# Reordering of the Vector engine's work on the first index-query block and the index key at the start of the sparse-attention layer

A Trainium2 kernel in raw Bass, reviewed for correctness before it was run.

## The reference

~~~python
import math
import jax, jax.numpy as jnp
from jax import lax
import numpy as np
D_MODEL = 2048
BATCH = 1
SEQ = 256
DEPTH = 2
N_MIXERS = 2
N_HEADS = 16
HEAD_DIM = D_MODEL // N_HEADS
DSA_KV_HEADS = 4
DSA_GROUP = N_HEADS // DSA_KV_HEADS
IDX_HEADS = 16
IDX_DIM = 128
TOPK_MAX = 256
Q_BLOCK = 128
D_FF = 5632
CONV_WIDTH = 3
ROPE_THETA = 10000.0
NORM_EPS = 1e-6
N_A_LAYERS = (DEPTH + 1) // 2
N_B_LAYERS = DEPTH // 2
DSA_Q_COLS = N_HEADS * HEAD_DIM
DSA_KV_COLS = DSA_KV_HEADS * HEAD_DIM
DSA_QI_COLS = IDX_HEADS * IDX_DIM
DSA_KI_COLS = IDX_DIM
DSA_WI_COLS = IDX_HEADS
DSA_IN_COLS = DSA_Q_COLS + 2 * DSA_KV_COLS + DSA_QI_COLS + DSA_KI_COLS + DSA_WI_COLS
kernel_name = "hybrid_stickbreaking_dsa_convffn"
def _rmsnorm(x, g):
    xf = x.astype(jnp.float32)
    y = xf * lax.rsqrt(jnp.mean(xf * xf, axis=-1, keepdims=True) + NORM_EPS)
    return (y * g.astype(jnp.float32)).astype(x.dtype)
def _rope_tables(seq_len, dim):
    inv_freq = 1.0 / (ROPE_THETA ** (jnp.arange(0, dim, 2, dtype=jnp.float32) / dim))
    ang = jnp.arange(seq_len, dtype=jnp.float32)[:, None] * inv_freq[None, :]
    return jnp.cos(ang), jnp.sin(ang)
def _rope(x, cos, sin):
    half = x.shape[-1] // 2
    shp = (x.shape[1],) + (1,) * (x.ndim - 3) + (half,)
    c = cos.reshape(shp).astype(x.dtype)
    s = sin.reshape(shp).astype(x.dtype)
    x1, x2 = x[..., :half], x[..., half:]
    return jnp.concatenate([x1 * c - x2 * s, x2 * c + x1 * s], axis=-1)
def _stick_breaking_attention(h, w_qkv, w_o):
    B, S, _ = h.shape
    qkv = (h @ w_qkv).reshape(B, S, 3, N_HEADS, HEAD_DIM)
    q = qkv[:, :, 0].transpose(0, 2, 1, 3)
    k = qkv[:, :, 1].transpose(0, 2, 1, 3)
    v = qkv[:, :, 2].transpose(0, 2, 1, 3)
    nb = S // Q_BLOCK
    q_blocks = q.reshape(B, N_HEADS, nb, Q_BLOCK, HEAD_DIM).transpose(2, 0, 1, 3, 4)
    s_pos = jnp.arange(S)
    scale = 1.0 / math.sqrt(HEAD_DIM)
    def one_block(args):
        qb, bi = args
        t_pos = bi * Q_BLOCK + jnp.arange(Q_BLOCK)
        z = jnp.einsum('bhtd,bhsd->bhts', qb, k).astype(jnp.float32) * scale
        mask = (s_pos[None, :] < t_pos[:, None])[None, None]
        neg_log_1m_beta = jnp.where(mask, jax.nn.softplus(z), 0.0)
        between = lax.cumsum(neg_log_1m_beta, axis=3, reverse=True) - neg_log_1m_beta
        log_a = jax.nn.log_sigmoid(z) - between
        a = jnp.where(mask, jnp.exp(log_a), 0.0)
        return jnp.einsum('bhts,bhsd->bhtd', a.astype(v.dtype), v)
    out = lax.map(one_block, (q_blocks, jnp.arange(nb)))
    out = out.transpose(1, 0, 3, 2, 4).reshape(B, S, N_HEADS * HEAD_DIM)
    return out @ w_o
def _dsa_attention(h, w_in, q_norm_g, k_norm_g, ik_norm_g, w_o):
    B, S, _ = h.shape
    proj = h @ w_in
    o0 = DSA_Q_COLS
    o1 = o0 + DSA_KV_COLS
    o2 = o1 + DSA_KV_COLS
    o3 = o2 + DSA_QI_COLS
    o4 = o3 + DSA_KI_COLS
    q = proj[..., :o0].reshape(B, S, N_HEADS, HEAD_DIM)
    k = proj[..., o0:o1].reshape(B, S, DSA_KV_HEADS, HEAD_DIM)
    v = proj[..., o1:o2].reshape(B, S, DSA_KV_HEADS, HEAD_DIM)
    qi = proj[..., o2:o3].reshape(B, S, IDX_HEADS, IDX_DIM)
    ki = proj[..., o3:o4]
    wi = proj[..., o4:]
    cos, sin = _rope_tables(S, HEAD_DIM)
    q = _rope(_rmsnorm(q, q_norm_g), cos, sin)
    k = _rope(_rmsnorm(k, k_norm_g), cos, sin)
    cos_i, sin_i = _rope_tables(S, IDX_DIM)
    qi = _rope(qi, cos_i, sin_i)
    ki = _rope(_rmsnorm(ki, ik_norm_g), cos_i, sin_i)
    topk = min(TOPK_MAX, S // 4)
    nb = S // Q_BLOCK
    q_b = q.reshape(B, nb, Q_BLOCK, N_HEADS, HEAD_DIM).swapaxes(0, 1)
    qi_b = qi.reshape(B, nb, Q_BLOCK, IDX_HEADS, IDX_DIM).swapaxes(0, 1)
    wi_b = wi.reshape(B, nb, Q_BLOCK, IDX_HEADS).swapaxes(0, 1)
    s_pos = jnp.arange(S)
    b_idx = jnp.arange(B)[:, None, None]
    idx_scale = 1.0 / math.sqrt(IDX_DIM)
    head_w_scale = 1.0 / math.sqrt(IDX_HEADS)
    attn_scale = 1.0 / math.sqrt(HEAD_DIM)
    def one_block(args):
        qb, qib, wib, bi = args
        t_pos = bi * Q_BLOCK + jnp.arange(Q_BLOCK)
        logits = jnp.einsum('bthe,bse->bths', qib, ki).astype(jnp.float32) * idx_scale
        score = jnp.einsum('bths,bth->bts', jax.nn.relu(logits),
                           wib.astype(jnp.float32)) * head_w_scale
        admissible = (s_pos[None, :] <= t_pos[:, None])[None]
        score = jnp.where(admissible, score, -jnp.inf)
        _, sel = lax.top_k(score, topk)
        k_sel = k[b_idx, sel]
        v_sel = v[b_idx, sel]
        valid = sel <= t_pos[None, :, None]
        qg = qb.reshape(B, Q_BLOCK, DSA_KV_HEADS, DSA_GROUP, HEAD_DIM)
        s = jnp.einsum('btgrd,btkgd->btgrk', qg, k_sel).astype(jnp.float32) * attn_scale
        s = jnp.where(valid[:, :, None, None, :], s, -jnp.inf)
        p = jax.nn.softmax(s, axis=-1)
        o = jnp.einsum('btgrk,btkgd->btgrd', p.astype(v.dtype), v_sel)
        return o.reshape(B, Q_BLOCK, N_HEADS * HEAD_DIM)
    out = lax.map(one_block, (q_b, qi_b, wi_b, jnp.arange(nb)))
    out = out.swapaxes(0, 1).reshape(B, S, N_HEADS * HEAD_DIM)
    return out @ w_o
def _conv_ffn(h, w_up, conv_w, conv_b, w_down):
    u = h @ w_up
    S = u.shape[1]
    up = jnp.pad(u, ((0, 0), (CONV_WIDTH - 1, 0), (0, 0)))
    c = conv_b
    for j in range(CONV_WIDTH):
        c = c + up[:, j:j + S] * conv_w[j]
    gate, val = jnp.split(c, 2, axis=-1)
    return (jax.nn.silu(gate) * val) @ w_down
def setup_inputs(seed: int = 0) -> dict:
    key = jax.random.key(seed)
    ks = jax.random.split(key, 16)
    f32 = jnp.float32
    def nrm(k, shape, fan_in):
        return jax.random.normal(k, shape, f32) * (fan_in ** -0.5)
    def gain(k, shape):
        return 1.0 + 0.02 * jax.random.normal(k, shape, f32)
    return {
        "x": jax.random.normal(ks[0], (BATCH, SEQ, D_MODEL), f32),
        "attn_norm_g": gain(ks[1], (DEPTH, D_MODEL)),
        "ffn_norm_g": gain(ks[2], (DEPTH, D_MODEL)),
        "sb_w_qkv": nrm(ks[3], (N_A_LAYERS, D_MODEL, 3 * N_HEADS * HEAD_DIM), D_MODEL),
        "sb_w_o": nrm(ks[4], (N_A_LAYERS, N_HEADS * HEAD_DIM, D_MODEL), N_HEADS * HEAD_DIM),
        "dsa_w_in": nrm(ks[5], (N_B_LAYERS, D_MODEL, DSA_IN_COLS), D_MODEL),
        "dsa_q_norm_g": gain(ks[6], (N_B_LAYERS, HEAD_DIM)),
        "dsa_k_norm_g": gain(ks[7], (N_B_LAYERS, HEAD_DIM)),
        "dsa_ik_norm_g": gain(ks[8], (N_B_LAYERS, IDX_DIM)),
        "dsa_w_o": nrm(ks[9], (N_B_LAYERS, N_HEADS * HEAD_DIM, D_MODEL), N_HEADS * HEAD_DIM),
        "ffn_w_up": nrm(ks[10], (DEPTH, D_MODEL, 2 * D_FF), D_MODEL),
        "ffn_conv_w": nrm(ks[11], (DEPTH, CONV_WIDTH, 2 * D_FF), CONV_WIDTH),
        "ffn_conv_b": 0.01 * jax.random.normal(ks[12], (DEPTH, 2 * D_FF), f32),
        "ffn_w_down": nrm(ks[13], (DEPTH, D_FF, D_MODEL), D_FF),
    }
def reference(x, attn_norm_g, ffn_norm_g, sb_w_qkv, sb_w_o, dsa_w_in, dsa_q_norm_g,
              dsa_k_norm_g, dsa_ik_norm_g, dsa_w_o, ffn_w_up, ffn_conv_w, ffn_conv_b,
              ffn_w_down):
    for i in range(DEPTH):
        h = _rmsnorm(x, attn_norm_g[i])
        j = i // N_MIXERS
        if i % N_MIXERS == 0:
            mix = _stick_breaking_attention(h, sb_w_qkv[j], sb_w_o[j])
        else:
            mix = _dsa_attention(h, dsa_w_in[j], dsa_q_norm_g[j], dsa_k_norm_g[j],
                                 dsa_ik_norm_g[j], dsa_w_o[j])
        x = x + mix
        h = _rmsnorm(x, ffn_norm_g[i])
        x = x + _conv_ffn(h, ffn_w_up[i], ffn_conv_w[i], ffn_conv_b[i], ffn_w_down[i])
    return x
_drawn_inputs = setup_inputs
def setup_inputs(seed=0):
    import zlib
    import numpy as np
    out = dict(_drawn_inputs(seed))
    spreads = {}
    factors = {'dsa_q_norm_g': 8.0, 'dsa_k_norm_g': 8.0, 'dsa_ik_norm_g': 3.512, 'ffn_conv_b': 3.808}
    for name, (base, spread) in spreads.items():
        noise = np.random.default_rng([zlib.crc32(name.encode()), seed]).standard_normal(out[name].shape)
        drawn = base * np.exp(spread * noise) if base else spread * noise
        out[name] = __import__('jax').numpy.asarray(drawn.astype(out[name].dtype))
    for name, factor in factors.items():
        out[name] = (out[name] * factor).astype(out[name].dtype)
    return out
~~~

## The kernel before

This version passed the check below.

Parts that the change does not touch are left out, as marked.

~~~python
from contextlib import ExitStack
import numpy as np
import concourse.bass as bass
from concourse import mybir
F32 = mybir.dt.float32
F32R = mybir.dt.float32r
ALU = mybir.AluOpType
ACT = mybir.ActivationFunctionType
AX = mybir.AxisListType
P = 128
D = 2048
T = 256
KT = D // P
FF = 5632
FT = FF // P
NH = 16
PAIRS = NH // 2
KVH = 4
TOPK = min(256, T // 4)
TI = TOPK
TOPK_STEPS = 2 * (2 + 2 * (TOPK // 8) - 1 + 8)
EPS = 1e-6
ATT_SCALE = float(P) ** -0.5
WI_SCALE = float(P) ** -0.5 * float(NH) ** -0.5
BIG = 1e30
PIECE = 1024
HALF = PIECE // 2
RING = 4
QKV0 = PAIRS * 12
DUOS = (PAIRS - 2) // 2
L0_LAST = QKV0 - 12
WO = 4 * 8
UPG = FF // 512
UP = UPG * 16
DN = 4 * (FT // 2)
# ... lines 36 to 42 left out
BASE_WO = (QKV0, L1_Q + 4 * PAIRS)
NPIECES = BASE_WO[1] + WO + UP + DN
GROUPS = 4 + 2 * UPG + 4
V_GAIN = 0
V_CONV = 4 * KT
V_DSA = V_CONV + 2 * UPG * 32
NV = V_DSA + 3
C_TRI, C_ONE, C_AVG, C_ID, C_SBM, C_CM, C_COS, C_SIN = 0, 128, 256, 384, 512, 640, 1024, 1280
NC = 1536
ZN = 2 * (T + P)
Z1 = 2 * T
def build(nc, x_in, w_all, vecs_in, consts_in, out):
    with ExitStack() as ctx:
        def sb(name, shape, dt=F32, to=ctx):
            return to.enter_context(nc.sbuf_tensor(name, shape, dt))
        def sem(name):
            return ctx.enter_context(nc.semaphore(name))
        psum = ctx.enter_context(nc.psum_tensor("psum", [P, 8, 512], F32))
# ... lines 61 to 152 left out
        ms_ready, ln_ready, rsn_ready = sem("ms_ready"), sem("ln_ready"), sem("rsn_ready")
        terms, roped, qr_ready = sem("terms"), sem("roped"), sem("qr_ready")
        lg_ready, rl_ready, sc_half, sc_ready = sem("lg_ready"), sem("rl_ready"), sem("sc_half"), sem("sc_ready")
        topk_s, early_zero = sem("topk_step"), sem("early_zero")
# ... lines 157 to 165 left out
        THREE = ((0, 0), (0, 1), (1, 0))
# ... lines 167 to 209 left out
        def _(act):
# ... lines 211 to 466 left out
            def evac_index(B, bank0, last_piece):
                act.wait_ge(piece_used, last_piece + 1)
                if not (isinstance(B, int) and B == 0):
                    act.wait_ge(qr_ready, B)
                n = T - TI
                act.copy(tu[:, :, TI:T], psum[:, bank0:bank0 + 2, n:2 * n]).then_inc(rb_copied, 1)
            def evac(B, bank0, nh, last_piece, nb, u=tu):
                act.wait_ge(piece_used, last_piece + 1)
                if u is tu:
                    act.wait_ge(qr_ready, B)
                act.copy(u[:, 0:nh, :], psum[:, bank0:bank0 + nh, T:2 * T]).then_inc(rb_copied, 1)
                if nb is not None:
# ... lines 479 to 587 left out
        def _(dve):
# ... lines 589 to 689 left out
            def k_low(j):
                dve.wait_ge(k_hi, j + 1)
                dve.tensor_tensor(k_hl[:, :, 1, :], k0[:, :, :], f32(k_hl[:, :, 0, :]), ALU.subtract).then_inc(k_ready, 1)
            def softplus_sum(j):
                dve.wait_ge(l_ready, j + 1)
                dve.scalar_tensor_tensor(out=sp[:, :], in0=z_all, scalar=0.0, in1=az[:, :],
                                         op0=ALU.max, op1=ALU.add).then_inc(sp_sum, 1)
            def softplus_low(j):
                dve.wait_ge(sp_hi, j + 1)
                dve.tensor_tensor(sp_hl[:, 1, :], sp[:, :], f32(sp_hl[:, 0, :]), ALU.subtract).then_inc(sp_ready, 1)
            def v_low(n, places):
                dve.wait_ge(v_hi, n + 1)
                for st in range(2):
                    off, src = places[st]
                    last = dve.scalar_tensor_tensor(out=v_hl[:, st, 1, off:512], in0=src, scalar=rs[:, T + st:T + st + 1],
                                                    in1=f32(v_hl[:, st, 0, off:512]), op0=ALU.mult, op1=ALU.subtract)
                last.then_inc(v_ready, 1)
            def l0_before(e, p):
                if e == 0:
                    k_low(p)
                if e == 3:
                    softplus_sum(p)
                    softplus_low(p)
                if e == 5:
                    l0_aw_lo(p)
                if e == 7:
                    l0_out(p)
            def l0_first():
                for e in range(12):
                    split(e + RING)
                    if e == 1:
                        norm(0, 3)
                    if e in (3, 4):
                        early_sums(e - 2)
                    if e == 5:
                        early_sums(3)
                        fold(0)
                    if e == 6:
                        q_add(0, 0)
                    if e == 8:
                        recip(0)
                        dve.wait_ge(rs_ready, 1)
                        dve.tensor_scalar(rsq[:, :], rs[:, 0:T], ATT_SCALE, None, ALU.mult).then_inc(rsq_ready, 1)
                        dve.wait_ge(rsq_ready, 1)
                        q_scale(0)
                        k_add(0, 2)
                    if e == 9:
                        q_low(0)
                    if e == 11:
                        v_low(0, [(T, psum[:, 4, st * T:(st + 1) * T]) for st in range(2)])
            def l0_two(i):
                c0, a = 12, 2 * i + 1
                for e in range(24):
                    split(c0 + e + RING, i, 24)
                    l0_before(e, a - 1)
                    if e == 3:
                        q_add(a, 0)
                    if e == 4:
                        q_scale(a)
                    if e == 6:
                        q_low(a)
                    if e == 7:
                        k_add(a, 2)
                    if e == 8:
                        k_low(a)
                    if e == 11:
                        softplus_sum(a)
                        softplus_low(a)
                    if e == 13:
                        l0_aw_lo(a)
                    if e == 15:
                        v_low(i + 1, [(0, psum[:, 4, :]), (0, psum[:, 0, :])])
                    if e == 17:
                        l0_out(a)
                    if e == 19:
                        q_add(a + 1, 1)
                        q_scale(a + 1)
                    if e == 21:
                        q_low(a + 1)
                    if e == 23:
                        k_add(a + 1, 3)
            def l0_last():
                j = PAIRS - 1
                for e in range(12):
                    split(L0_LAST + e + RING)
                    l0_before(e, j - 1)
                    if e == 3:
                        q_add(j, 0)
                    if e == 4:
                        q_scale(j)
                    if e == 6:
                        q_low(j)
                    if e == 7:
                        k_add(j, 2)
                    if e == 8:
                        k_low(j)
                    if e == 11:
                        softplus_sum(j)
                        softplus_low(j)
                        v_low(DUOS + 1, [(T, psum[:, 4, st * T:(st + 1) * T]) for st in range(2)])
            l0_first()
            with dve.Fori(0, DUOS) as i:
                l0_two(i)
            l0_last()
            def l0_tail(e):
                if e == 1:
                    l0_aw_lo(PAIRS - 1)
                if e == 3:
                    l0_out(PAIRS - 1)
            out_groups(BASE_WO[0], 8, 1, 0, l0_tail)
            def conv_scalars(layer, i, val, k, j):
                return vecs[:, bass.ds(V_CONV + layer * UPG * 32 + times(i, 32) + val * 16 + k * 4 + j, 1)]
            def up_slot(layer, i, e):
                val = int(e >= 15)
                u = 2 * UPG * layer + 2 * i + val
                f = UPG * layer + i
                if e in (7, 15):
                    dve.wait_ge(ub_copied, u + 1)
                    dve.tensor_tensor(part[:, :, :], psum[:, 4 * val:4 * val + 4, 0:T], part[:, :, :], ALU.add).then_inc(acc_free, 1)
                    dve.wait_ge(acc_free, GROUPS * layer + 4 + 2 * i + val + 1)
                    dve.tensor_tensor(upad[:, :, 2:T + 2], part[:, :, :], over_heads(rs[:, 0:T], 4), ALU.mult).then_inc(up_scaled, 1)
                if e in (9, 17):
                    dve.wait_ge(tap0, u + 1)
                    for j, done in ((1, tap1), (2, tap2)):
                        for k in range(4):
                            last = dve.scalar_tensor_tensor(out=conv[:, k, :], in0=upad[:, k, j:j + T], scalar=conv_scalars(layer, i, val, k, j),
                                                            in1=conv[:, k, :], op0=ALU.mult, op1=ALU.add)
                        last.then_inc(done, 1)
                        dve.wait_ge(done, u + 1)
                if e == 18:
                    dve.wait_ge(silu_ready, f + 1)
                    dve.tensor_tensor(gates[:, :, :], gates[:, :, :], conv[:, :, :], ALU.mult).then_inc(gated, 1)
                if e == 20:
                    dve.wait_ge(h_hi, f + 1)
                    dst = hid[:, bass.ds(4 * i, 4), :]
                    dve.tensor_tensor(dst[:, :, T:2 * T], gates[:, :, :], f32(dst[:, :, 0:T]), ALU.subtract).then_inc(h_ready, 1)
            def mlp_layer(layer):
                base = BASE_WO[layer] + WO
                m = 1 + 2 * layer
                if layer == 0:
                    dve.wait_ge(pads_zero, 1)
                    dve.wait_ge(vecs_in_s, 16)
                for e in range(7):
                    if e == 1:
                        norm(m, 3)
                    split(base + e + RING)
                    if e == 4:
                        recip(m)
                        dve.wait_ge(rs_ready, m + 1)
                with dve.Fori(0, UPG) as i:
                    for e in range(7, 23):
                        split(base + e + RING, i, 16)
                        up_slot(layer, i, e)
                out_groups(base + UP, FT // 2, 2 + 2 * layer, 7)
            mlp_layer(0)
            def evac_index(B, bank0):
                n = T - TI
                dve.wait_ge(rb_copied, B + 1)
                dve.tensor_tensor(tu[:, :, TI:T], psum[:, bank0:bank0 + 2, 0:n], tu[:, :, TI:T], ALU.add).then_inc(rb_sum, 1)
            def evac(B, bank0, nh, nb, u=tu):
                dve.wait_ge(rb_copied, B + 1)
                dve.tensor_tensor(u[:, 0:nh, :], psum[:, bank0:bank0 + nh, 0:T], u[:, 0:nh, :], ALU.add).then_inc(rb_sum, 1)
                dve.wait_ge(rb_sum, B + 1)
                dve.tensor_tensor(u[:, 0:nh, :], u[:, 0:nh, :], over_heads(rs[:, 0:T], nh), ALU.mult).then_inc(rb_u, 1)
            def rope_index(B, after):
                n = T - TI
                dve.wait_ge(rb_sum, B + 1)
                dve.tensor_tensor(ra[:, :, TI:T], tu[:, :, TI:T], cos_t[:, TI:T].unsqueeze(1).to_broadcast([P, 2, n]), ALU.mult)
                for lo, hi in ((0, P // 2), (P // 2, 0)):
                    last = dve.tensor_tensor(rb[hi:hi + P // 2, :, TI:T], tu[lo:lo + P // 2, :, TI:T],
                                             sin_t[lo:lo + P // 2, TI:T].unsqueeze(1).to_broadcast([P // 2, 2, n]), ALU.mult)
                last.then_inc(terms, 1)
                dve.wait_ge(terms, B + 1)
                if after is not None:
                    dve.wait_ge(*after)
                dve.tensor_tensor(qr[:, :, TI:T], ra[:, :, TI:T], rb[:, :, TI:T], ALU.add).then_inc(qr_ready, 1)
            def rope(B, nh, nb, c_t, s_t, dst, after=None, parts=("cos", "sin", 1), u=tu):
                if "cos" in parts:
                    dve.wait_ge(rb_u, nb + 1)
                    dve.tensor_tensor(ra[:, 0:nh, :], u[:, 0:nh, :], over_heads(c_t, nh), ALU.mult)
                if "sin" in parts:
                    for lo, hi in ((0, P // 2), (P // 2, 0)):
                        last = dve.tensor_tensor(rb[hi:hi + P // 2, 0:nh, :], u[lo:lo + P // 2, 0:nh, :],
                                                 s_t[lo:lo + P // 2, :].unsqueeze(1).to_broadcast([P // 2, nh, T]), ALU.mult)
                    last.then_inc(terms, 1)
                    dve.wait_ge(terms, B + 1)
                    dve.tensor_tensor(ra[:, 0:nh, :], ra[:, 0:nh, :], rb[:, 0:nh, :], ALU.add).then_inc(roped, 1)
                if 1 in parts:
                    if after is not None:
                        dve.wait_ge(*after)
                    dve.wait_ge(roped, nb + 1)
                    dve.wait_ge(rsn_ready, nb + 1)
                    dve.tensor_tensor(dst, ra[:, 0:nh, :], rsn[:, 0:nh, :], ALU.mult).then_inc(qr_ready, 1)
            def rope_prev(B, kind, nb=None, parts=("cos", "sin", 1)):
                if kind == "ki":
                    rope(B, 1, nb, rope_c[:, 2, :], rope_s[:, 2, :], ki[:, :].unsqueeze(1), u=tki)
                elif kind == "qi":
                    first = isinstance(B, int) and B == 0
                    rope_index(B, None if first else (lg_ready, B - 1))
                elif kind == "k":
                    rope(B, 2, nb, rope_c[:, 1, :], rope_s[:, 1, :], k_all[:, 2 * (B - 9):2 * (B - 9) + 2, :])
                else:
                    after = (lg_ready, 8) if isinstance(B, int) and B == 11 else (s_ready, B - 11)
                    rope(B, 2, nb, rope_c[:, 0, :], rope_s[:, 0, :], qr[:, :, :], after, parts)
            def add_scores(t):
                dve.wait_ge(rl_ready, t + 1)
                for h in range(2):
                    dve.wait_ge(sc_half if h else sc_ready, t + 1)
                    for th in range(2):
                        c = slice(at[th], at[th] + width[th])
                        last = dve.scalar_tensor_tensor(out=score[:, c], in0=rl[:, h, c], scalar=wi_s[:, th, bass.ds(2 * t + h, 1)],
                                                        in1=score[:, c], op0=ALU.mult, op1=ALU.add)
                    last.then_inc(sc_ready if h else sc_half, 1)
            step = [0]
            def both(op):
                for th in (1, 0):
                    if step[0] >= 2:
                        dve.wait_ge(topk_s, step[0] - 1)
                    op(th, slice(at[th], at[th] + width[th])).then_inc(topk_s, 1)
                    step[0] += 1
            def mask_scores():
                dve.wait_ge(sc_ready, PAIRS + 1)
                both(lambda th, c: dve.tensor_tensor(score[:, c], score[:, c], cmask[:, c], ALU.add))
                both(lambda th, c: dve.tensor_copy(work[:, c], score[:, c]))
            def top_rounds(lo, hi):
                for r in range(lo, hi):
                    both(lambda th, c: dve.max(top8[:, th, :], work[:, c]))
                    if r < TOPK // 8 - 1:
                        both(lambda th, c: dve.match_replace(work[:, c], top8[:, th, :], work[:, c], -3e38))
            def select(part):
                thr = top8[:, :, 7:8]
                if part == 0:
                    both(lambda th, c: dve.tensor_scalar(work[:, c], score[:, c], thr[:, th, :], None, ALU.is_gt))
                    both(lambda th, c: dve.tensor_reduce(tk_n[:, th, 0:1], work[:, c], AX.X, ALU.add))
                    both(lambda th, c: dve.tensor_scalar(tk_n[:, th, 1:2], tk_n[:, th, 0:1], -1.0, float(TOPK), ALU.mult, ALU.add))
                    both(lambda th, c: dve.tensor_scalar(score[:, c], score[:, c], thr[:, th, :], None, ALU.is_equal))
                else:
                    both(lambda th, c: dve.tensor_tensor_scan(cum[:, c], ones[:, 0:width[th]], score[:, c], 0.0, ALU.mult, ALU.add))
                    both(lambda th, c: dve.scalar_tensor_tensor(out=score[:, c], in0=cum[:, c], scalar=tk_n[:, th, 1:2], in1=score[:, c],
                                                                op0=ALU.is_le, op1=ALU.mult))
                    both(lambda th, c: dve.tensor_tensor(work[:, c], work[:, c], score[:, c], ALU.add))
                    both(lambda th, c: dve.scalar_tensor_tensor(out=selm[:, c], in0=work[:, c], scalar=BIG, in1=cmask2[:, c],
                                                                op0=ALU.mult, op1=ALU.add))
            def maxes(t):
                dve.wait_ge(s_ready, t + 1)
                for th in range(2):
                    last = dve.tensor_reduce(mx[:, th, :], psum[:, 6:8, at[th]:at[th] + width[th]], AX.X, ALU.max)
                last.then_inc(mx_ready, 1)
                dve.wait_ge(mx_ready, t + 1)
                dve.tensor_scalar(nmx[:, :, :], mx[:, :, :], -ATT_SCALE, None, ALU.mult).then_inc(nm_ready, 1)
            def normalise(t):
                dve.wait_ge(p_ready, t + 1)
                dve.reciprocal(rc[:, :, :], sums[:, :, :]).then_inc(rc_ready, 1)
                dve.wait_ge(rc_ready, t + 1)
                for h in range(2):
                    for th in range(2):
                        c = slice(at[th], at[th] + width[th])
                        last = dve.tensor_scalar(pr[:, h, c], pr[:, h, c], rc[:, th, h:h + 1], None, ALU.mult)
                last.then_inc(pn_ready, 1)
            def out_lo(t):
                dve.wait_ge(att_hi, PAIRS + t + 1)
                dst = att[:, bass.ds(2 * t, 2), :]
                dve.tensor_tensor(dst[:, :, T:2 * T], psum[:, 4, :].rearrange("p (h t) -> p h t", h=2), f32(dst[:, :, 0:T]),
                                  ALU.subtract).then_inc(att_ready, 1)
            def index_weights():
                dve.wait_ge(wi_turned, 1)
                dve.wait_ge(rcs_s, 1)
                for th in range(2):
                    last = dve.tensor_scalar(wi_s[:, th, :], psum[:, 4, th * P:th * P + NH], rs[:, T + th:T + th + 1], rcs[:, th:th + 1],
                                             ALU.mult, ALU.mult)
                last.then_inc(wis_ready, 1)
                dve.wait_ge(wis_ready, 1)
            for e in range(4):
                if e == 0:
                    norm_low(2, 3)
                split(L1_QI0 + e + RING)
                if e == 0:
                    norm_sum(2, 3)
                if e == 2:
                    dve.wait_ge(cst_in, 32)
                    for n in range(3):
                        dve.tensor_scalar(rope_c[:, n, :], cos_t, vecs[:, V_DSA + n:V_DSA + n + 1], None, ALU.mult)
                        last = dve.tensor_scalar(rope_s[:, n, :], sin_t, vecs[:, V_DSA + n:V_DSA + n + 1], None, ALU.mult)
                    last.then_inc(tables_ready, 1)
                    dve.tensor_scalar(cmask2[:, :], cmask, -BIG, None, ALU.add).then_inc(tables_ready, 1)
                    dve.memset(score[:, :], 0.0).then_inc(sc_ready, 1)
                    dve.memset(qr[:, :, 0:TI], 0.0).then_inc(early_zero, 1)
                    dve.memset(ones[:, :], 1.0).then_inc(ones_set, 1)
                    dve.wait_ge(ones_set, 1)
                    dve.wait_ge(tables_ready, 2)
            evac_index(0, 0)
            for e in range(4):
                split(L1_KI + e + RING)
                if e == 0:
                    recip(2)
                    dve.wait_ge(rs_ready, 3)
                    dve.tensor_scalar(rcs[:, :], rs[:, T:T + 2], WI_SCALE, None, ALU.mult).then_inc(rcs_s, 1)
                    rope_prev(0, "qi")
                if e == 1:
                    evac(1, 2, 1, 0, tki)
            dve.wait_ge(wi_copied, 1)
            dve.tensor_tensor(wi_t[:, :], psum[:, 3, 0:T], wi_t[:, :], ALU.add).then_inc(wi_sum, 1)
            def block1(B, i, per, par, nb, prev, t_score, t_soft, t_av, base, extra=None):
                for e in range(4):
                    if e == 0 and t_soft is not None:
                        maxes(t_soft)
                        normalise(t_soft)
                    if e == 0 and prev is not None and prev[0] == "qi":
                        rope_prev(B - 1, *prev)
                    split(base + e + RING, i, per)
                    if e == 1 and t_score is not None:
                        add_scores(t_score)
                    if e == 1 and prev is not None and prev[0] != "qi":
                        rope_prev(B - 1, *prev)
                    if e == 3 and nb is None:
                        evac_index(B, 2 * par)
                    elif e == 3:
                        evac(B, 2 * par, 2, nb)
                    if e == 3:
                        if t_av is not None:
                            out_lo(t_av)
                    if extra is not None:
                        extra(e)
            block1(2, None, 0, 0, None, ("ki", 0), None, None, None, L1_QI, lambda e: index_weights() if e == 3 else None)
            with dve.Fori(0, 3) as i:
                block1(3 + 2 * i, i, 8, 1, None, ("qi",), 2 * i, None, None, L1_QI + 4)
                block1(4 + 2 * i, i, 8, 0, None, ("qi",), 2 * i + 1, None, None, L1_QI + 8)
            for e in range(8):
                split(L1_V + e + RING)
                if e % 4 == 0:
                    add_scores(6 + e // 4)
                if e == 1:
                    rope_prev(8, "qi")
                if e == 4:
                    mask_scores()
                if e >= 5:
                    top_rounds(2 * (e - 5), 2 * (e - 4))
            def topk_a(e):
                if e == 0:
                    top_rounds(6, 8)
            def topk_b(e):
                if e == 0:
                    select(0)
            def topk_c(e):
                if e == 3:
                    select(1)
            block1(9, None, 0, 0, 1, None, None, None, None, L1_K, topk_a)
            block1(10, None, 0, 1, 2, ("k", 1), None, None, None, L1_K + 4, topk_b)
            block1(11, None, 0, 0, 3, ("k", 2), None, None, None, L1_Q, topk_c)
            block1(12, None, 0, 1, 4, ("q", 3), None, None, None, L1_Q + 4)
            with dve.Fori(0, 3) as i:
                block1(13 + 2 * i, i, 8, 0, 5 + 2 * i, ("q", 4 + 2 * i), None, 2 * i, 2 * i, L1_Q + 8)
                block1(14 + 2 * i, i, 8, 1, 6 + 2 * i, ("q", 5 + 2 * i), None, 2 * i + 1, 2 * i + 1, L1_Q + 12)
            def l1_head(e):
                if e in (0, 3):
                    maxes(6 + e // 3)
                    if e == 0:
                        rope_prev(18, "q", 10, ("cos",))
                    normalise(6 + e // 3)
                if e == 1:
                    rope_prev(18, "q", 10, (1,))
            def l1_tail(e):
                if e == 0:
                    rope_prev(18, "q", 10, ("sin",))
                if e == 2:
                    out_lo(6)
                if e == 5:
                    out_lo(7)
            out_groups(BASE_WO[1], 8, 3, 0, l1_tail, l1_head)
            mlp_layer(1)
            add_last()
        @block.tensor
        def _(pe):
            def mm(o, lhsT, rhs, start=False):
                return pe.matmul(o, lhsT, rhs, start=start, stop=True, skip_group_check=True)
            def proj(c, i, per, bank0, act_in, kts, k0_, cols, first, by_tile=False, by_col=False, upper_free=None):
                if by_tile:
                    pe.wait_ge(lo_half, 1)
                else:
                    pe.wait_ge(lo_ready, times(i, per) + c + 1)
                s = c % RING
                for ct in range(cols // P):
                    if ct == 2 and upper_free is not None:
                        pe.wait_ge(*upper_free)
                    for kk in range(kts):
                        w = slice(kk * cols + ct * P, kk * cols + (ct + 1) * P)
                        k = k0_ + kk
                        if by_tile and ct == 0 and kk == 2:
                            pe.wait_ge(lo_ready, c + 1)
                        if by_tile and ct == 0:
                            pe.wait_ge(xg_tile, kk + 1)
                        mm(psum[:, bank0 + ct, :], w_hi[:, s, w], act_in[:, k, :], first and kk == 0)
                        last = mm(psum[:, bank0 + ct, 0:T], w_lo[:, s, w], act_in[:, k, 0:T])
                    if by_col:
                        last.then_inc(col_done, 1)
                if not by_col:
                    last.then_inc(piece_used, 1)
            def proj_index(c, i, per, bank0, k0_, first, by_pair=False):
                pe.wait_ge(lo_ready, times(i, per) + c + 1)
                s = c % RING
                n = T - TI
                for ct in range(2):
                    out2 = psum[:, bank0 + ct, 0:2 * n].rearrange("p (a t) -> p a t", a=2)
                    for kk in range(4):
                        if by_pair and ct == 0 and kk == 0:
                            pe.wait_ge(xg_pair, 1)
                        if by_pair and ct == 0 and kk == 2:
                            pe.wait_ge(xg_ready, 11)
                        w = slice(kk * 256 + ct * P, kk * 256 + (ct + 1) * P)
                        both = xg[:, k0_ + kk, :].rearrange("p (a t) -> p a t", a=2)[:, :, TI:T]
                        mm(out2, w_hi[:, s, w], both, first and kk == 0)
                        last = mm(psum[:, bank0 + ct, 0:n], w_lo[:, s, w], xg[:, k0_ + kk, TI:T])
                last.then_inc(piece_used, 1)
            def proj_tokens(c, i, per, places, kts, k0_, cols, first):
                pe.wait_ge(lo_ready, times(i, per) + c + 1)
                s = c % RING
                for kk in range(kts):
                    w = slice(kk * cols, (kk + 1) * cols)
                    for th in range(2):
                        k = k0_ + kk
                        new = first and kk == 0 and places[th][1]
                        x_hi, x_lo = xg[:, k, th * P:(th + 1) * P], xg[:, k, T + th * P:T + (th + 1) * P]
                        mm(places[th][0], x_hi, w_hi[:, s, w], new)
                        mm(places[th][0], x_hi, w_lo[:, s, w])
                        last = mm(places[th][0], x_lo, w_hi[:, s, w])
                last.then_inc(piece_used, 1)
            def stat(m, bank):
                pe.wait_ge(fold_ready, 2 * (m + 1))
                if m == 0:
                    pe.wait_ge(avg_in, 16)
                mm(psum[:, bank, 0:T], avg_d[:, :], gates[:, 0, :], True)
                for th in range(2):
                    last = mm(psum[:, bank, T + th:T + th + 1], gates[:, 0, th * P:(th + 1) * P], avg_d[:, 0:1])
                last.then_inc(stat_ready, 1)
            def settle(bank):
                for n in range(3):
                    mm(psum[:, bank, 0:T], xg[:, 0, 0:P], xg[:, 1, 0:T], True)
                    mm(psum[:, bank, 0:P], xg[:, 0, 0:P], xg[:, 1, 0:P], True)
            def out_groups(base, layer, per, src, n0, ready, tail=None):
                for g in range(4):
                    n = GROUPS * layer + n0 + g
                    if g >= 2 or n0:
                        pe.wait_ge(acc_free, n - 1)
                    for e in range(per):
                        upper = ready(e) if g == 0 else None
                        final = layer and n0 and g == 3 and e == per - 1
                        proj(base + g * per + e, None, 0, 4 * (g % 2), src, 2, 2 * e, 512, e == 0, by_col=final, upper_free=upper)
                        if tail and g == 0:
                            tail(e)
            def l0_logits(j):
                pe.wait_ge(q_ready, j + 1)
                pe.wait_ge(k_ready, j + 1)
                pe.wait_ge(z_seeded, j + 1)
                for h in range(2):
                    for kp, qp in THREE:
                        mm(psum[:, 5, h * T:(h + 1) * T], k_hl[:, h, kp, 0:P], q_hl[:, h, qp, :])
                        last = mm(psum[:, 6, h * P:(h + 1) * P], k_hl[:, h, kp, P:T], q_hl[:, h, qp, P:T])
                last.then_inc(z_ready, 1)
            def l0_tri(j):
                pe.wait_ge(sp_ready, j + 1)
                late = psum[:, 5, :].rearrange("p (h t) -> p h t", h=2)[:, :, P:T]
                for part_ in range(2):
                    mm(psum[:, 5, :], tri_r[:, :], sp_hl[:, part_, 0:Z1])
                    mm(late, neg_r[:, :], sp_hl[:, part_, Z1:ZN].rearrange("p (h t) -> p h t", h=2))
                    last = mm(psum[:, 6, 0:T], tri_r[:, :], sp_hl[:, part_, Z1:ZN])
                last.then_inc(la_ready, 1)
            def l0_av(j, n_v, off):
                pe.wait_ge(a_ready, j + 1)
                pe.wait_ge(v_ready, n_v)
                if not (isinstance(j, int) and j == 0):
                    pe.wait_ge(att_ready, j)
                for h in range(2):
                    for n, (vp, ap) in enumerate(THREE):
                        mm(psum[:, 7, h * T:(h + 1) * T], v_hl[:, 0, vp, off + h * P:off + (h + 1) * P], aw_hl[:, ap, h * T:(h + 1) * T], h == 0 and n == 0)
                        last = mm(psum[:, 7, h * T + P:(h + 1) * T], v_hl[:, 1, vp, off + h * P:off + (h + 1) * P],
                                  aw_hl[:, ap, Z1 + h * P:Z1 + (h + 1) * P])
                last.then_inc(o_ready, 1)
            def v_single(c, q):
                proj_tokens(c, None, 0, ((psum[:, 4, 0:T], True), (psum[:, 4, T:2 * T], False)), 4, 4 * q, 256, q == 0)
            def l0_before(e, p, n_v):
                if e == 2:
                    l0_logits(p)
                if e == 5:
                    l0_tri(p)
                if e == 7:
                    l0_av(p, n_v, T)
            def l0_first():
                for e in range(12):
                    if e in (2, 4, 6):
                        pe.wait_ge(xg_ready, e // 2)
                    if e < 8:
                        q = e // 2
                        proj(e, None, 0, e % 2 * 2, xg, 4, 4 * q, 256, q == 0, by_tile=e == 0)
                    else:
                        v_single(e, e - 8)
                    if e == 8:
# ... lines 1186 to 1280 left out
            def logits(t):
                pe.wait_ge(qr_ready, t + 2)
                if isinstance(t, int) and t == 0:
                    pe.wait_ge(early_zero, 1)
# ... lines 1285 to 1290 left out
            def scores(t, g):
                pe.wait_ge(qr_ready, t + 12)
                pe.wait_ge(s_seeded, t + 1)
                for h in range(2):
# ... lines 1295 to 1404 left out
def kernel(x, attn_norm_g, ffn_norm_g, sb_w_qkv, sb_w_o, dsa_w_in, dsa_q_norm_g, dsa_k_norm_g, dsa_ik_norm_g, dsa_w_o,
# ... lines 1406 to 1419 left out
    kv = KVH * P
    q, k, v, qi, kk, wi = np.split(win, np.cumsum([D, kv, kv, D, P]), axis=1)
    def mlp(layer):
        up = a["up"][layer]
        both = np.concatenate([_pieces(up[:, :FF], 2, 512), _pieces(up[:, FF:], 2, 512)], axis=1)
        return flat(both, _pieces(a["dn"][layer], 2, 512))
    qip = _pieces(qi, 4, 256)
    w_all = np.concatenate(
        flat(*l0, _pieces(a["wo0"][0], 2, 512)) + mlp(0)
# ... lines 1429 to 1445 left out
    aps = {n: nc.dram_tensor(n, v.shape, F32, kind="ExternalInput").ap() for n, v in ins.items()}
    out = nc.dram_tensor("out_t", (P, KT, T), F32, kind="ExternalOutput").ap()
# ... lines 1448 to 1452 left out
~~~

## The change

The index key has the longer chain after its projection: hi/lo sum, scaling by the row norm, mean square, and then rope. The change evacuates the key on the Vector engine before roping index-query block 0, so the Scalar and Tensor engines can start on the key's norm while the Vector engine ropes the queries. The key's rope shares the scratch buffers `ra` and `rb` with the query rope, so it now first waits on `qr_ready`.

~~~diff
--- before.py
+++ after.py
@@ -881,8 +881,9 @@
                     dve.wait_ge(rsn_ready, nb + 1)
                     dve.tensor_tensor(dst, ra[:, 0:nh, :], rsn[:, 0:nh, :], ALU.mult).then_inc(qr_ready, 1)
             def rope_prev(B, kind, nb=None, parts=("cos", "sin", 1)):
                 if kind == "ki":
+                    dve.wait_ge(qr_ready, 1)
                     rope(B, 1, nb, rope_c[:, 2, :], rope_s[:, 2, :], ki[:, :].unsqueeze(1), u=tki)
                 elif kind == "qi":
                     first = isinstance(B, int) and B == 0
                     rope_index(B, None if first else (lg_ready, B - 1))
@@ -983,11 +984,11 @@
                 if e == 0:
                     recip(2)
                     dve.wait_ge(rs_ready, 3)
                     dve.tensor_scalar(rcs[:, :], rs[:, T:T + 2], WI_SCALE, None, ALU.mult).then_inc(rcs_s, 1)
-                    rope_prev(0, "qi")
                 if e == 1:
                     evac(1, 2, 1, 0, tki)
+                    rope_prev(0, "qi")
             dve.wait_ge(wi_copied, 1)
             dve.tensor_tensor(wi_t[:, :], psum[:, 3, 0:T], wi_t[:, :], ALU.add).then_inc(wi_sum, 1)
             def block1(B, i, per, par, nb, prev, t_score, t_soft, t_av, base, extra=None):
                 for e in range(4):
~~~

## The check

The check is the build for the chip, then a run in the instruction-level simulator with its race detector on. The run must end, and the outputs must be finite and agree with the reference within bounds. The ways it can end:

A. it passes
B. a data race: two accesses to the same memory (SBUF, PSUM or DRAM) that nothing orders, a PSUM bank conflict among them
C. a semaphore race: a wait that different increments can meet, or an increment or clear that is not ordered with a wait and can change what the wait sees
D. deadlock or hang: instructions wait on each other for ever, whether the build finds the cycle, the simulator stops, or the run times out
E. NaN or inf turns up in an output or on the way
F. wrong values: finite, but they differ from the reference by more than the check allows
G. a read of memory that was never written or still holds another tile's data, or an access out of bounds
H. the build refuses the kernel: no space, an operand or instruction that the hardware rules do not allow, or a check of the builder such as low-precision accumulation
I. the chip stops the program with an error

## The review, before the run

Only the Vector engine's order changes. The old order was `rope_prev(0, "qi")`, `split(L1_KI + 1 + RING)`, `evac(1, 2, 1, 0, tki)`. The new order is split, evac, rope. The key's own rope stays in `block1(2, ...)` at e == 1 and gains `dve.wait_ge(qr_ready, 1)`.

**Scratch `ra` and `rb` (highest risk).** `rope_index(0)` writes both and its last add reads both. The key's rope then rewrites `ra[:, 0:1, :]` and `rb`.
- Before the change, the key's `dve.wait_ge(rb_u, nb + 1)` also covered this hazard, because the op that raises `rb_u` followed the query rope in program order.
- After the change, `rb_u` reaches 1 before the query rope starts, so that wait no longer covers it.
- The Trainium skill's page "VectorE: DVE Perf Modes" says program order alone does not make dependent Vector instructions safe, so a replacement is needed.
- The new wait is that replacement. `qr_ready` becomes 1 exactly on the add that last reads `ra` and `rb`, and it stands ahead of both the "cos" and the "sin" writes.

**Counts.**
- `rb_sum`: `evac_index(0, 0)` makes it 1 and `evac(1, ...)` makes it 2. `rope_index(0)` waits for 1, which is already met by the increment that wrote `tu`.
- `rb_copied`: `evac(1)` waits for 2, the second Scalar copy.
- `terms`: the query rope still makes it 1 and the key still makes it 2, matching `dve.wait_ge(terms, B + 1)`.
- `qr_ready`: the query still gives 1 and the key 2, so `logits(0)` with `t + 2` still means both. All visible increments of these Vector-side counters come from the Vector engine in unchanged relative order. The "ki" branch runs once, outside any loop.

**Deadlock.** A cycle would need the split or `evac(1)` to depend on the delayed query rope.
- `evac(1)` needs `rb_copied` at 2. The Scalar side waits on `piece_used` and skips the `qr_ready` wait because `u` is `tki`, not `tu`.
- The key's pieces L1_KI and L1_KI+1 were split during the preceding four-piece loop, since the ring runs four ahead. The Tensor engine can finish them without the query rope.
- The first visible Tensor wait on `qr_ready` is for 2, in `logits(0)`, after both ropes.
- The new wait for 1 follows its own increment on the same engine, so it cannot stick.

**`tu` and `tki`.** `rope_index(0)` reads `tu` later than before. The next writer is the Scalar `evac_index(2)`, which waits `qr_ready` at 2, so it cannot overwrite early. `tki` is a separate argument. In the passing version the Scalar copy into it was already not held back by the query rope, so aliasing with `tu`, `ra`, `rb` or `qr` is unlikely.

**`qr`.** The query rope writes only `TI:T`, and the memset of `0:TI` is untouched. The readers wait for 2 and for `early_zero`.

**PSUM.** `evac(1)` reads bank 2 after `rb_copied` reaches 2, hence after the key's matmuls and the Scalar read. The query rope touches no PSUM. Nothing visible refills bank 2 before block 3.

**`rs`.** `dve.wait_ge(rs_ready, 3)` stays at e == 0, ahead of `evac(1)`'s multiplication.

**Operands and numerics.** Every instruction, slice, dtype and operand partition is unchanged, and so is the arithmetic. The top-k choice sees the same bits.

**Least trusted place.** The Scalar branch after `if nb is not None:` is not shown. The key's norm work there can now overlap `rope_index(0)`. It would race only if its scratch were `ra`, `rb`, `qr` or `tu`. The general rope for later blocks starts "cos" after `rb_u` alone and writes "sin" with no wait for the norm, so `ra` and `rb` are poor candidates. `qr` holds the early zeros that `logits(0)` needs. `tu` is the tensor being normalised for k and q. `rope_index` does not touch `rsn`.

Chances: A 91%, B 4%, C 1%, D 2%, E 0.5%, F 0.5%, G 0.5%, H 0.3%, I 0.2%.

Forecast: A

## The result

The version passed the check. It also gave the right result on a Trainium2 chip.

## An earlier try

An earlier version of this change failed with a data race:

~~~text
RaceCondition: Single-core race (core 0)
WRITE(ra) without proper synchronization with prior op READ(ra) which is DVE instruction #836, but this WRITE is only synchronized with DVE instructions through #835.
Prior Instruction I-3247 : DVE TensorTensor wait:S[terms]>=1 out=[dt.float32@qr_set+64:[[512, 128], [256, 2], [1, 192]]] in=[dt.float32@ra_set+64:[[512, 128], [256, 2], [1, 192]], dt.float32@rb_set+64:[[512, 128], [256, 2], [1, 192]]] op=AluOpType.add  update:S[qr_ready]++1
Current Instruction I-3259 : DVE TensorTensor wait:S[rb_u]>=1 out=[dt.float32@ra_set:[[512, 128], [1, 256]]] in=[dt.float32@tki_set:[[256, 128], [1, 256]], dt.float32@rope_c_set+512:[[768, 128], [1, 256]]] op=AluOpType.mult 
~~~

From that version to this one:

~~~diff
--- before.py
+++ after.py
@@ -876,18 +876,19 @@
                     dve.tensor_tensor(ra[:, 0:nh, :], ra[:, 0:nh, :], rb[:, 0:nh, :], ALU.add).then_inc(roped, 1)
                 if 1 in parts:
                     if after is not None:
                         dve.wait_ge(*after)
                     dve.wait_ge(roped, nb + 1)
                     dve.wait_ge(rsn_ready, nb + 1)
                     dve.tensor_tensor(dst, ra[:, 0:nh, :], rsn[:, 0:nh, :], ALU.mult).then_inc(qr_ready, 1)
             def rope_prev(B, kind, nb=None, parts=("cos", "sin", 1)):
                 if kind == "ki":
+                    dve.wait_ge(qr_ready, 1)
                     rope(B, 1, nb, rope_c[:, 2, :], rope_s[:, 2, :], ki[:, :].unsqueeze(1), u=tki)
                 elif kind == "qi":
                     first = isinstance(B, int) and B == 0
                     rope_index(B, None if first else (lg_ready, B - 1))
                 elif kind == "k":
                     rope(B, 2, nb, rope_c[:, 1, :], rope_s[:, 1, :], k_all[:, 2 * (B - 9):2 * (B - 9) + 2, :])
                 else:
                     after = (lg_ready, 8) if isinstance(B, int) and B == 11 else (s_ready, B - 11)
                     rope(B, 2, nb, rope_c[:, 0, :], rope_s[:, 0, :], qr[:, :, :], after, parts)
~~~

## Which parts matter

Each of these was run through the same check:

- the change without its part at lines 885 to 885 (from `rope(B, 1, nb, rope_c[:, 2, :], rope_s[:, 2, :], ki[:, :].unsqueeze(1)`) of the kernel before: failed with a data race ("RaceCondition: Single-core race (core 0) / WRITE(ra) without proper synchronization with prior op READ(ra) which is DVE instruction #836, but this WRITE is only synchronized with DVE instructions through #835. / Prior Instruction I-3247 : DVE TensorTensor wait:S[terms]>=1 out=[dt.float32@qr_set+64:[[512, 128], [256, 2], [1, 192]]] in=[dt.float32@ra_set+64:[[512, 128], [256, 2], [1, 192]], dt.float32@rb_set+64:[[512, 128], [256, 2], [1, 192]]] op=AluOpType.add  update:S[qr_ready]++1")
- the change without its part at lines 987 to 990 (from `rope_prev(0, "qi")`) of the kernel before: passed the check

## Why

The riskiest place is the scratch pair `ra` and `rb`. `rope_index(0)` fills both, and its last add reads both into `qr[:, :, TI:T]`. The key's rope then rewrites `ra[:, 0:nh, :]` and `rb`. With `TI` = 64 and `T` = 256, the add reads columns 64 to 255 of both heads. The key's cos product writes columns 0 to 255 of head 0, so the two overlap in 192 columns.

In the kernel before, the order came from program order plus a wait on a later Vector instruction. The add stood ahead of the multiplication in `evac(1, 2, 1, 0, tki)` that raises `rb_u`. The key's `dve.wait_ge(rb_u, nb + 1)` therefore waited on a later Vector instruction, and the detector accepted that as covering the add as well.

Moving the rope behind `evac` breaks this cover. The multiplication that raises `rb_u`, like the sum in `evac` that raises `rb_sum` to 2, now stands ahead of the query rope, so the waits on them say nothing about the add.

The earlier try shows the result. The detector named the add as #836 and found the write synchronized only through #835. The add carries `wait:S[terms]>=1`, so #835 is most likely the sin product that raised `terms`; that reading is an inference from the code. Everything up to that product was thus known to the key's rope as finished, but the add itself was not.

The added `dve.wait_ge(qr_ready, 1)` closes the gap. The add ends in `.then_inc(qr_ready, 1)`, so the count becomes 1 only when the last reader of `ra` and `rb` is done. The wait stands ahead of the whole `rope(...)` call, so it covers the cos write to `ra` and the sin writes to `rb`. The tool stopped at `ra`; no message about `rb` is shown.

The runs with a part left out divide the roles. The reorder without the wait races. The wait with the old order passes, so there the wait is harmless, and the earlier cover already sufficed. The wait is needed only because of the reorder.

The wait cannot hang. The add that raises `qr_ready` comes earlier on the same engine, in the four-piece loop, and the key's rope comes later, in `block1(2, ...)`. The add itself waits on `terms` at 1, raised just before it; for block 0 `after` is `None`, so nothing from another engine is awaited there.

The other counts keep their order. `evac_index(0, 0)` makes `rb_sum` 1 and `evac(1, ...)` makes it 2, so the delayed `rope_index(0)` finds its wait for 1 met. `terms` and `qr_ready` still go to 1 with the query and 2 with the key.

`tu` now stays in use longer. Its next writer shown is the Scalar `evac_index` for block 2, held by `act.wait_ge(qr_ready, B)` at 2. The Scalar call for block 1 is not shown; since the Vector `evac(1, 2, 1, 0, tki)` adds onto `tki`, the copy should go there, and then it skips that wait because `u is tu` is false.

A small slip with the same effect would be to put the new wait after the cos product. The write to `ra` would again stand ahead of it; that variant was not run.

The evidence does not settle whether the reorder saves time, since no timing is shown. It also shows no run of the unguarded version on a chip.

## On a chip

This version also gave the right result on a Trainium2 chip, so that question is answered for the runs made there. Whether the version without the wait would give wrong numbers on a chip is not run: the skill page "VectorE: DVE Perf Modes" reports stale read-after-write between Vector instructions, while the hazard here is a write after a read, for which no measurement is shown.

## The review in hindsight

The review forecast A and was right. The deciding step was "`rb_u` reaches 1 before the query rope starts, so that wait no longer covers it", followed by finding that `qr_ready` rises on the add that last reads both scratch buffers. That is the hazard the detector reported in the earlier try, and the wait that removed it.

The review also noted correctly that the wait stands ahead of both the "cos" and the "sin" writes, and checked that it follows its own increment on the same engine.

One flaw is small but real. To show that a replacement was needed, the review cited the skill page as saying that program order alone does not make "dependent Vector instructions" safe; that wording is the review's own. What that page measured is a read after a write on one engine. The hazard here is a write after a read. The conclusion that the check demands a wait is confirmed by the race message, not by that page.

## What to carry to other kernels

When an instruction moves within one engine's stream, list the waits that used to cover it only because a later instruction raised the awaited semaphore. Here a wait on `rb_u` protected `ra` and `rb` only while the `rb_u` increment stood after their last reader. After such a move, check that the next writer waits, ahead of its first write, for a count that proves the last reader complete, for example one that the reader itself or a later compute instruction of its engine must bring, or that an explicit drain stands between them. Here the detector asked for a wait that covers the reader although reader and writer are on the same engine.
